# A change to a kernel

A Trainium2 kernel in Tile for eight cores. Each change is traced through the code before it is run; then its result is given, and at the end why.

## The inputs

From the reference program:

~~~python
D_MODEL = 2048
BATCH = 1
SEQ = 256
DEPTH = 2
N_A_LAYERS = max(1, DEPTH // 2)
N_B_LAYERS = DEPTH - N_A_LAYERS
S5_GROUP_CH = 16
S5_GROUPS = D_MODEL // S5_GROUP_CH
S5_STATE = 64
HEAD_DIM = 128
N_HEADS = D_MODEL // HEAD_DIM
N_KV_HEADS = 4
DILATED_PATTERNS = ((128, 1), (512, 4), (2048, 16))
N_GROUPS = len(DILATED_PATTERNS)
FFN_HIDDEN = ((8 * D_MODEL // 3 + 255) // 256) * 256
EPS = 1e-6
NEG_INF = -1e30
kernel_name = "yoco_s5_dilated_attention_hybrid"
_drawn_inputs = setup_float32
def setup_float32(seed: int = 0) -> dict:
    key = jax.random.key(0)
    ks = jax.random.split(key, 24)
    f32 = jnp.float32
    def nrm(k, shape, scale):
        return jax.random.normal(k, shape, f32) * scale
    na, nbl, D, F = N_A_LAYERS, N_B_LAYERS, D_MODEL, FFN_HIDDEN
    G, P, C = S5_GROUPS, S5_STATE, S5_GROUP_CH
    x = nrm(ks[0], (BATCH, SEQ, D), 1.0)
    n_idx = jnp.arange(P, dtype=f32)
    s5_lam_re = -0.5 + nrm(ks[1], (na, G, P), 0.01)
    s5_lam_im = math.pi * n_idx + nrm(ks[2], (na, G, P), 0.01)
    s5_log_dt = jax.random.uniform(ks[3], (na, G), f32, math.log(1e-3), math.log(1e-1))
    s5_b_re = nrm(ks[4], (na, G, P, C), (2 * C) ** -0.5)
    s5_b_im = nrm(ks[5], (na, G, P, C), (2 * C) ** -0.5)
    s5_c_re = nrm(ks[6], (na, G, C, P), (2 * P) ** -0.5)
    s5_c_im = nrm(ks[7], (na, G, C, P), (2 * P) ** -0.5)
    s5_d = nrm(ks[8], (na, D), 1.0)
    s5_w_glu = nrm(ks[9], (na, D, 2 * D), D ** -0.5)
    a_norm_mix = 1.0 + nrm(ks[10], (na, D), 0.02)
    ffn_norm = 1.0 + nrm(ks[11], (DEPTH, D), 0.02)
    ffn_w_in = nrm(ks[12], (DEPTH, D, 2 * F), D ** -0.5)
    ffn_w_out = nrm(ks[13], (DEPTH, F, D), F ** -0.5)
    b_norm_mix = 1.0 + nrm(ks[14], (nbl, D), 0.02)
    attn_w_q = nrm(ks[15], (nbl, D, N_GROUPS * N_HEADS * HEAD_DIM), D ** -0.5)
    attn_w_o = nrm(ks[16], (nbl, N_HEADS * HEAD_DIM, D), (N_HEADS * HEAD_DIM) ** -0.5)
    kv_norm = 1.0 + nrm(ks[17], (D,), 0.02)
    w_kv = nrm(ks[18], (D, 2 * N_KV_HEADS * HEAD_DIM), D ** -0.5)
    final_norm = 1.0 + nrm(ks[19], (D,), 0.02)
    return {"x": x, "s5_lam_re": s5_lam_re, "s5_lam_im": s5_lam_im, "s5_log_dt": s5_log_dt,
            "s5_b_re": s5_b_re, "s5_b_im": s5_b_im, "s5_c_re": s5_c_re, "s5_c_im": s5_c_im,
            "s5_d": s5_d, "s5_w_glu": s5_w_glu, "a_norm_mix": a_norm_mix,
            "ffn_norm": ffn_norm, "ffn_w_in": ffn_w_in, "ffn_w_out": ffn_w_out,
            "b_norm_mix": b_norm_mix, "attn_w_q": attn_w_q, "attn_w_o": attn_w_o,
            "kv_norm": kv_norm, "w_kv": w_kv, "final_norm": final_norm}
def setup_float32(seed=0):
    import zlib
    import numpy as np
    out = dict(_drawn_inputs(seed))
    spreads = {}
    factors = {'s5_lam_re': 8.0,
     's5_b_re': 3.469,
     's5_b_im': 3.482,
     's5_c_re': 3.502,
     's5_c_im': 3.472,
     'a_norm_mix': 6.004,
     'ffn_norm': 2.867,
     'b_norm_mix': 8.0,
     'kv_norm': 8.0,
     'final_norm': 2.913}
    for name, (base, spread) in spreads.items():
        noise = np.random.default_rng([zlib.crc32(name.encode()), seed]).standard_normal(out[name].shape)
        drawn = base * np.exp(spread * noise) if base else spread * noise
        out[name] = jnp.asarray(drawn.astype(out[name].dtype))
    for name, factor in factors.items():
        out[name] = (out[name] * factor).astype(out[name].dtype)
    return out
def setup_inputs():
    return {k: jnp.asarray(v).astype(jnp.bfloat16) for k, v in setup_float32(0).items()}
~~~

## The kernel

This version passes the check below. Parts that the changes do not touch are left out, as marked.

~~~python
import math
import ml_dtypes
import numpy as np
from concourse import mybir
import concourse.bass as bass
F16 = mybir.dt.float16
F32 = mybir.dt.float32
BF = mybir.dt.bfloat16
U16 = mybir.dt.uint16
ACT = mybir.ActivationFunctionType
OP = mybir.AluOpType
AX = mybir.AxisListType
C3 = ("core_a", "core_b", "hbm")
GROUPS = [list(range(8))]
EPS = 1e-6
HID = 704
# ... lines 17 to 25 stand in the diff
        "s5_b_re": (None, C3, None, None), "s5_b_im": (None, C3, None, None),
        "s5_c_re": (None, C3, None, None), "s5_c_im": (None, C3, None, None),
        "s5_d": (None, C3), "a_norm_mix": (None, C3), "ffn_norm": (None, C3),
        "final_norm": (C3,),
        "ffn_w_out": (None, C3, None), "attn_w_o": (None, None, C3),
    }
def _consts():
    p = np.arange(128)
    c16 = np.zeros((128, 400), np.float16)
    c16[:, :128] = np.eye(128)
    c16[(p + 64) % 128, 128 + p] = 1.0
    c16[:, 256:272] = (p[:, None] % 16 == np.arange(16)[None])
    c16[:, 272:400] = (p[:, None] // 16 == p[None] // 16)
    c32 = np.zeros((128, NC32), np.float32)
    c32[:, 0] = np.where(p < 64, 1.0, -1.0)
    c32[:, 1] = -0.5
    c32[:, 2] = -c32[:, 0]
    c32[:, 3] = math.pi / 2
    c32[:, 4:36] = np.arange(1, 33)[None]
    c32[:, 36:45] = np.arange(9)[None]
    c32[:, 45:54] = np.arange(9)[None] / TWO_PI
    c32[:, 54] = c32[:, 0] * TURN
# ... lines 48 to 53 stand in the diff
    for qb, kb in ((0, 0), (1, 0), (1, 1)):
        d = (128 * qb + p)[:, None] - (128 * kb + p)[None]
        for ok in ((d >= 0) & (d <= 128), (d >= 0) & (d % 4 == 0), (d >= 0) & (d % 16 == 0)):
            out.append(np.where(ok, 0.0, -1e30))
# ... lines 58 to 70 stand in the diff
        sb = es.enter_context(tc.sbuf_pool(name="sb", bufs=1))
        wk = es.enter_context(tc.sbuf_pool(name="wk", bufs=2))
        s5es = ExitStack()
        s5p = s5es.enter_context(tc.sbuf_pool(name="s5p", bufs=1))
        ps = es.enter_context(tc.psum_pool(name="ps", bufs=1))
        def mm(name, shape=(128, 512), dt=F32):
            return ps.tile(list(shape), dt, name=name, tag="mm", bufs=7)
# ... lines 78 to 116 stand in the diff
        xr = sb.tile([128, 2, 256], BF, name="xr")
        cb = sb.tile([128, 1152], BF, name="cb")
        gL = sb.tile([128, 256], BF, name="gL")
        colv = lambda ap: ap.rearrange("(k p) -> p k", p=128)
        with nc.allow_non_contiguous_dma(reason="per-partition vectors"):
            SP.dma_start(out=dsk[:], in_=colv(ins["s5_d"][0]))
        MASK = [cb[:, 0:384], cb[:, 384:1152]]
        wq_insts = []
        gate = [None, 0]
        SYNC = mybir.DependencyInfo(mybir.DependencyClass.Sync, mybir.DependencyReason.DATA)
        def wdma(out, in_, depth=3):
            d = SP.dma_start(out=out, in_=in_)
            if gate[1]:
                tc.add_manual_dep(d.ins, gate[0].ins.name, SYNC, reason="exchange first")
                gate[1] -= 1
            if len(wq_insts) >= depth:
                tc.add_manual_dep(d.ins, wq_insts[-depth].ins.name, SYNC, reason="few weight loads in flight")
            wq_insts.append(d)
        def bcast(h, ev, msg):
            with tc.collective(replica_groups=GROUPS, stream=f"half{h}", shared_outs=[ev[:]], sems=1) as cc:
                inc = cc.remote_dma_broadcast_einops(ev[:].bitcast(U16), msg.bitcast(U16), remote_sem=cc.sems[0], repeat="R p f -> S p R f")
                cc.wait_inc(cc.sems[0], inc, acquire=[ev[:]])
        def a2a(h, ev, msg):
            with tc.collective(replica_groups=GROUPS, stream=f"half{h}", shared_outs=[ev[:]], sems=1) as cc:
                inc = cc.remote_dma_broadcast_einops(ev[:], msg, remote_sem=cc.sems[0], rearrange="R p S f -> S p R f")
                cc.wait_inc(cc.sems[0], inc, acquire=[ev[:]])
        small = lambda name, n=1, dt=F32: wk.tile([128, n], dt, name=name, bufs=4)
        def rsqrt_mean(out, ss, n):
            t = wk.tile([128, n], F32, name="rst", bufs=4)
            V.tensor_scalar(t[:], ss, 1.0 / 2048, EPS, OP.mult, OP.add)
            P.tensor_tensor(out, t[:], MHALF.broadcast_to([128, n]), OP.pow)
        def exchange(parts):
            with tc.collective(replica_groups=GROUPS, shared_outs=[ev[:] for ev, _, _ in parts], sems=len(parts)) as cc:
                incs = []
                for i, (ev, msg, a) in enumerate(parts):
                    if a:
                        incs.append(cc.remote_dma_broadcast_einops(ev[:], msg, remote_sem=cc.sems[i], rearrange="R p S f -> S p R f"))
                    else:
                        incs.append(cc.remote_dma_broadcast_einops(ev[:].bitcast(U16), msg.bitcast(U16), remote_sem=cc.sems[i], repeat="R p f -> S p R f"))
                for i, (ev, _, _) in enumerate(parts):
                    cc.wait_inc(cc.sems[i], incs[i], acquire=[ev[:]])
        ET = mybir.EngineType
        stile = lambda shape, dt, name, **kw: s5p.tile(list(shape), dt, name=name, **kw)
        bc = lambda ap, ax, shape: ap.unsqueeze(ax).broadcast_to(list(shape))
        u32 = lambda ap: ap.bitcast(mybir.dt.uint32)
        def f32v(gt, name):
            o = sb.tile(list(gt.shape), F32, name=name)
            V.tensor_copy(o[:], gt[:])
            return o
        wm_ps = mm("wm_ps")
        def warm(n):
            for _ in range(n):
                T.matmul(wm_ps[:, 0:128], lhsT=I16, rhs=I16, start=True, stop=True)
        with tc.manual_schedule(engines={ET.PE, ET.Activation, ET.DVE, ET.Pool}):
            Bz = stile([128, 2, 1152], F16, "Bz")
            V.memset(Bz[:].bitcast(F32), 0.0)
            St = stile([128, 16, 33], F16, "St")
            V.memset(St[:, :, 0], 0.0)
            m8 = stile([128, 16, 32], F32, "m8")
            V.memset(m8[:, :, 0], 0.0)
            l_ps = tr("l_ps", (128, 2, 16), BF)
            for a in range(2):
                T.transpose(l_ps[:, a, :], lam[:, 2 * a:2 * a + 2, :].rearrange("g a p -> g (a p)"), IB[0:16, 0:16])
            dt_ = stile([128, 16], F32, "dt_")
            S.activation(dt_[:], ldt[:], ACT.Exp)
            LR = stile([128, 2, 16], F32, "LR")
# ... lines 183 to 198 stand in the diff
            ssl = stile([128, 1], F32, "ssl")
            junk = stile([128, 512], BF, "junk")
            gate[:] = [V.scalar_tensor_tensor(junk[:], xs[:], 1.0, xs[:], OP.mult, OP.mult, accum_out=ssl[:]), 3]
            wglu = sb.tile([128, 16, 512], BF, name="wglu")
            wg_v = ins["s5_w_glu"][0].rearrange("(k p) c -> p k c", p=128)
            for q in range(4):
                for v in range(2):
                    wdma(wglu[:, 4 * q:4 * q + 4, 256 * v:256 * v + 256],
                         wg_v[:, 4 * q:4 * q + 4, bass.ds(pid * 256 + 2048 * v, 256)])
            wdma(xr[:], ins["x"][0].rearrange("(h p) c -> p h c", h=2)[:, :, bass.ds(pid * 256, 256)])
            win = [None, None]
            def load_in(l, lo=0, hi=16):
                if lo == 0:
                    win[l] = sb.tile([128, 16, 2 * HID], BF, name=f"win{l}", tag="win")
                v = ins["ffn_w_in"][l].rearrange("(k p) c -> p k c", p=128)
                n = 1 if l else 2
                for q in range(lo, hi, n):
                    m = min(q + n, hi)
                    for u in range(2):
                        wdma(win[l][:, q:m, HID * u:HID * u + HID],
                             v[:, q:m, bass.ds(pid * HID + 5632 * u, HID)], depth=4 if l else 3)
            small_loads = [(gQ[0:16, :], ins["b_norm_mix"][0].rearrange("(k p) -> k p", p=128)),
                           (gQ[16:32, :], ins["kv_norm"][:].rearrange("(k p) -> k p", p=128))]
            small_loads += [(gF[:, l], colv(ins["ffn_norm"][l])) for l in range(2)]
            with nc.allow_non_contiguous_dma(reason="per-partition vectors"):
                for o, i in small_loads:
                    tc.add_manual_dep(SP.dma_start(out=o, in_=i).ins, wq_insts[-1].ins.name, SYNC, reason="not needed early")
            load_in(0, 0, 8)
# ... lines 227 to 241 stand in the diff
            warm(6)
            c_ps = tr("c_ps", (128, 2, 2, 128), BF)
            for w in range(2):
                for hf in range(2):
                    T.transpose(c_ps[:, w, hf, :], cn[:, hf, w:w + 2, :].rearrange("q a p -> q (a p)"), IB)
            bX = stile([128, 2, 16, 16], F16, "bX")
            cT = stile([128, 2, 16, 16], F16, "cT")
            S.copy(bX[:, 0].rearrange("p c g -> p g c"), bn[:])
# ... lines 250 to 267 stand in the diff
            V.tensor_tensor(ft[:, 2], ft[:, 2], LR[:, 1], OP.mult)
            V.tensor_tensor(ft[:, 3], ft[:, 3], ft[:, 4], OP.add)
            V.tensor_tensor(ft[:, 2], ft[:, 5], ft[:, 2], OP.subtract)
            V.tensor_tensor(f[:, 0], ft[:, 3], ft[:, 1], OP.mult)
# ... lines 272 to 351 stand in the diff
            S.preload_act_table(ACT.Gelu_apprx_tanh)
            BD = stile([128, 2, 8, 128], F16, "BD")
            ksb = stile([128, 2, 128], F16, "ksb")
            def kern(hf):
                k_ps = mm("k_ps", (128, 128))
                for g in range(8):
                    for w in range(2):
                        T.matmul(k_ps[:], lhsT=Bz[:, hf, g * 128:g * 128 + 128],
                                 rhs=ct[:, w, 0:8, :, 8 * hf + g].rearrange("p k c -> p (k c)"), start=g == 0 and w == 0, stop=False)
                T.matmul(k_ps[:, 0:16], lhsT=I16, rhs=dm[:, hf], start=False, stop=True)
                S.copy(ksb[:, hf], k_ps[:])
            def blockdiag(hf):
# ... lines 364 to 372 stand in the diff
                    T.matmul(ut_ps[:, hf, s, :], lhsT=h0n[:, s, 128 * hf:128 * hf + 128], rhs=I16, start=True, stop=True)
            uT = stile([128, 2, 128, 2], F16, "uT")
            S.copy(uT[:].rearrange("p h t s -> p h s t"), ut_ps[:])
            uTv = uT[:].rearrange("p h (j q) s -> p h j (q s)", q=4)
# ... lines 377 to 390 stand in the diff
                    T.matmul(y_pss[hf][:, :, tau:8], lhsT=BD[:, hf, tau, :], rhs=uTv[:, hf, :, 0:8 - tau],
                             start=tau == 0, stop=False, skip_group_check=True)
            intra(0)
            ys_ps = mm("ys_ps", (128, 4, 128))
            for g in range(16):
                b, gq = g // 4, g % 4
# ... lines 397 to 403 stand in the diff
            g_ps = tr("g_ps", (128, 32), BF)
            T.transpose(g_ps[:], gQ[:], IB[0:32, 0:32])
            V.tensor_copy(gN[:].rearrange("p t k -> p (t k)"), g_ps[:])
            z = stile([128, 2, 2, 128], F16, "z")
            for hf in range(2):
                y_ps = y_pss[hf]
                for hi in range(2):
                    b = 2 * hf + hi
                    for i in range(8):
                        T.matmul(y_ps[64 * hi:64 * hi + 64, :, i], lhsT=ys[:, i].rearrange("p g c -> p (g c)"),
                                 rhs=I16[:, 32 * b:32 * b + 32], start=False, stop=(i == 7 and hi == 1), skip_group_check=True)
                gate[:] = [S.activation(z[:, :, hf, :], y_ps[:].rearrange("p (h a) i -> p h (a i)", h=2), ACT.Gelu_apprx_tanh), 3]
            warm(40)
        load_in(0, 8, 13)
        evz, evx, evp, evo = {}, {}, {}, {}
        def recv(tag, n):
            return (lt if tag[0] == "q" else sb).tile([128, 8, n], F16, name="ev_" + tag, tag="ev_" + tag, bufs=1)
        for h in range(2):
            evz[h] = recv(f"c{h}", 256)
        exchange([(evz[h], z[:, h].rearrange("p k t -> p (k t)"), False) for h in range(2)])
        s5es.close()
        lt = es.enter_context(tc.sbuf_pool(name="lt", bufs=1, reuse_waits="tile"))
        def load_out(l):
            w = lt.tile([128, 6, 2048], BF, name=f"wout{l}", tag="wout")
            src = ins["ffn_w_out"][l]
            for a in range(5):
# ... lines 430 to 434 left out
        wq = lt.tile([128, 16, 3, 256], BF, name="wq")
        wkv = lt.tile([128, 16, 2, 128], BF, name="wkv")
        wo = lt.tile([128, 16, 256], BF, name="wo")
        wout = [None, None]
        def load_attn():
            wq_v = ins["attn_w_q"][0].rearrange("(k p) (g c) -> p k g c", p=128, g=3)
            wkv_v = ins["w_kv"][:].rearrange("(k p) (t c) -> p k t c", p=128, t=2)
# ... lines 442 to 448 left out
        def load_o():
            wo_v = ins["attn_w_o"][0].rearrange("(k p) c -> p k c", p=128)
            for q in range(4):
                wdma(wo[:, 4 * q:4 * q + 4, :], wo_v[:, 4 * q:4 * q + 4, :], depth=4)
        def scale_kv():
            for kt in range(16):
                S.mul(wkv[:, kt].bitcast(F16), wkv[:, kt], gN[:, 1, kt:kt + 1])
# ... lines 456 to 459 left out
        def norm_post(h, gain):
# ... lines 461 to 465 left out
            for k in range(2):
                T.transpose(t_ps[:, k, :], x16[:, 128 * k:128 * k + 128], I16)
# ... lines 468 to 477 left out
        def row_scale(ev):
            ss = small("ss")
            V.tensor_reduce(ss[:], ev[:, :, 256:258].bitcast(F32).rearrange("p r o -> p (r o)"), AX.X, OP.add)
# ... lines 481 to 488 left out
        def residual(h, p, name, last=False):
            old = xcur[h]
            if not last:
                x16s[h] = wk.tile([128, 256], F16, name="x16")
                V.tensor_tensor(x16s[h][:], p, old[:], OP.add)
            def late():
                xcur[h] = wk.tile([128, 256], F32, name=name, tag="xres", bufs=6)
                V.tensor_tensor(xcur[h][:], p, old[:], OP.add)
# ... lines 497 to 499 left out
        def glu(h, mid=nop):
            p = mm("glu_ps")
            for kt in range(16):
                T.matmul(p[:], lhsT=act_half(evz[h], kt), rhs=wglu[:, kt, :], start=kt == 0, stop=kt == 15)
# ... lines 504 to 506 left out
            S.activation(th[:], p[:, 256:512], ACT.Tanh, scale=0.5)
            t = wk.tile([128, 256], F32, name="glu_t")
            V.scalar_tensor_tensor(t[:], th[:], 1.0, p[:, 0:256], OP.add, OP.mult)
            x16 = wk.tile([128, 256], F16, name="x16")
            V.scalar_tensor_tensor(x16[:], t[:], 0.5, xr[:, h], OP.mult, OP.add)
            x16s[h] = x16
            def late():
                xcur[h] = wk.tile([128, 256], F32, name="x1", tag="xres", bufs=6)
                V.scalar_tensor_tensor(xcur[h][:], t[:], 0.5, xr[:, h], OP.mult, OP.add)
            xlate[h] = late
        a16s, aTs = {}, {}
        def a_tr(h, bi):
            c0, cw_ = CHUNKS[bi]
            t_ps = tr("a_ps", (128, 2, 128), F16)
            T.transpose(t_ps[:, 0, :], a16s[h][:, c0:c0 + 128], I16)
            if cw_ == 256:
                T.transpose(t_ps[:, 1, :], a16s[h][:, c0 + 128:c0 + 256], I16)
            else:
                for i in range(2):
                    T.transpose(t_ps[64 * i:64 * i + 64, 1, :], a16s[h][:, 640:704], I16)
            V.tensor_copy(aTs[h][:, 2 * bi:2 * bi + 2, :], t_ps[:])
        def ffn_in(h, l, ev, mids, at={}, before_last=nop):
# ... lines 529 to 532 left out
            for bi, (c0, cw_) in enumerate(CHUNKS):
                if bi == 2:
                    before_last()
                p = mm("in_ps", (128, 2, cw_))
                for kt in range(16):
                    T.matmul(p[:], lhsT=act_half(ev, kt), rhs=w[:, kt, :].rearrange("p (u c) -> p u c", u=2)[:, :, c0:c0 + cw_],
# ... lines 539 to 541 left out
                    if (bi, kt) in at:
                        at[bi, kt]()
                sg = wk.tile([128, 256], F32, name="sg")
                S.activation(sg[:, 0:cw_], p[:, 0, :], ACT.Silu, scale=r[:])
                V.scalar_tensor_tensor(a16s[h][:, c0:c0 + cw_], p[:, 1, :], r[:], sg[:, 0:cw_], OP.mult, OP.mult)
                mids[bi]()
        evc = {}
        def out_k(h, l, p, kt, start, stop):
            o, cols, hi = p
            if kt < 5:
                T.matmul(o, lhsT=aTs[h][:, kt, :], rhs=cols(wout[l][:, kt, 1024 * hi:1024 * hi + 1024]), start=start, stop=stop)
            else:
                m = slice(64 * hi, 64 * hi + 64)
                T.matmul(o, lhsT=aTs[h][m, 5, :], rhs=cols(wout[l][m, 5, 0:1024]), start=start, stop=stop)
        def ffn_out(h, l, mids, first=nop, inner=nop):
            pm = wk.tile([128, 8, 256], F16, name="pm", tag="pm")
            done = 0
            def evict(done, b, p):
                (V.tensor_copy if done == 3 else S.copy)(pm[:, 2 * b:2 * b + 2, :].rearrange("p a c -> p (a c)"), p)
                mids[done]()
            held = []
            for q in range(2):
                pp = []
                for hi in range(2):
                    pp.append((mm("out_ps")[:], lambda w: w[:, 512 * q:512 * q + 512], hi))
# ... lines 567 to 592 left out
        def ffn_sum(h):
            s_ps = mm("s_ps", (128, 256))
            for R in range(8):
                T.matmul(s_ps[:], lhsT=I16, rhs=evc[h][:, R, :], start=R == 0, stop=R == 7)
            residual(h, s_ps[:], "x2")
        def ffn_sum_v(h):
            t4 = wk.tile([128, 4, 256], F16, name="t4", bufs=1)
            V.tensor_tensor(t4[:], evc[h][:, 0:4, :], evc[h][:, 4:8, :], OP.add)
            V.tensor_tensor(t4[:, 0:2], t4[:, 0:2], t4[:, 2:4], OP.add)
            t1 = wk.tile([128, 256], F32, name="t1", bufs=1)
            def rest(last=False):
                V.tensor_tensor(t1[:], t4[:, 0], t4[:, 1], OP.add)
                residual(h, t1[:], "x2", last)
            return rest
        kT = sb.tile([128, 256], F16, name="kT")
        vv = sb.tile([128, 2, 128], F16, name="vv")
        rs, sqs, k16s, qTs, oms = {}, {}, {}, {}, {}
        att = {}
        def kv(h, ev, mid=nop, pre=nop):
# ... lines 612 to 615 left out
            kv_ps = mm("kv_ps", (128, 256))
            for kt in range(16):
                T.matmul(kv_ps[:], lhsT=act_half(ev, kt), rhs=wkv[:, kt].rearrange("p t c -> p (t c)").bitcast(F16), start=kt == 0, stop=kt == 15)
# ... lines 619 to 622 left out
            S.mul(vv[:, h, :], kv_ps[:, 128:256], r[:])
            qTs[h] = wk.tile([128, 3, 2, 128], F16, name="qT")
            oms[h] = wk.tile([128, 2, 128], F16, name="om")
        def k_tr(h):
            kt_ps = tr("kt_ps", (128, 128), F16)
            T.transpose(kt_ps[:], k16s[h][:], I16)
            V.tensor_copy(kT[:, 128 * h:128 * h + 128], kt_ps[:])
        def qproj(h, ev, g, at={}):
            q_ps = mm("q_ps", (128, 2, 128))
            for j in range(2):
                for kt in range(16):
                    T.matmul(q_ps[:, j, :], lhsT=wq[:, kt, g, 128 * j:128 * j + 128].bitcast(F16), rhs=act_half(ev, kt), start=kt == 0, stop=kt == 15)
                    if (j, kt) in at:
                        at[j, kt]()
            S.copy(qTs[h][:, g], q_ps[:])
        def scores(h, j):
            sp = []
            for b in range(h + 1):
                s_ps = mm("sc_ps", (128, 384))
                sp.append(s_ps)
                T.matmul(s_ps[:], lhsT=IB, rhs=MASK[h][:, 384 * b:384 * b + 384], start=True, stop=False, skip_group_check=True)
                for g in range(3):
                    T.matmul(s_ps[:, 128 * g:128 * g + 128], lhsT=qTs[h][:, g, j, :], rhs=kT[:, 128 * b:128 * b + 128],
# ... lines 646 to 650 left out
            if h:
                V.scalar_tensor_tensor(nb[:], nm[:, 0:1], nm[:, 1:2], sqs[h][:], OP.min, OP.mult)
            else:
                V.tensor_tensor(nb[:], nm[:], sqs[h][:], OP.mult)
            pr = wk.tile([128, 2, 384], F16, name="pr")
            l = small("l", 2)
            for b in range(h + 1):
                S.activation(pr[:, b], sp[b][:], ACT.Exp, bias=nb[:], scale=sqs[h][:], accum_out=l[:, b:b + 1])
            att[h, j] = (pr, l)
        def softmax_sum(h, j):
            pr, l = att[h, j]
            if h:
                V.tensor_tensor(l[:, 0:1], l[:, 0:1], l[:, 1:2], OP.add)
# ... lines 664 to 666 left out
            V.tensor_scalar_mul(dg[:], I16, rl[:])
            att[h, j] = (pr, dg)
        pts = {}
        def p_tr(h, j):
            pr, dg = att[h, j]
            pt_ps = mm("pt_ps", (128, 2, 128))
            for b in range(h + 1):
                for g in range(3):
                    T.matmul(pt_ps[:, b, :], lhsT=pr[:, b, 128 * g:128 * g + 128], rhs=dg[:], start=g == 0, stop=g == 2)
            pt = pts[j] = wk.tile([128, 2, 128], F16, name="pt")
            V.tensor_copy(pt[:, 0:h + 1], pt_ps[:, 0:h + 1])
        def p_v(h, j):
            o_ps = mm("o_ps", (128, 128))
            for b in range(h + 1):
                T.matmul(o_ps[:], lhsT=vv[:, b, :], rhs=pts[j][:, b, :], start=b == 0, stop=b == h)
            S.copy(oms[h][:, j, :], o_ps[:])
# ... lines 683 to 685 left out
        def wo_mm(h):
            p = mm("wo_ps", (128, 256))
            for kt in range(16):
                T.matmul(p[:], lhsT=act_half(evo[h], kt), rhs=wo[:, kt, :], start=kt == 0, stop=kt == 15)
            residual(h, p[:], "x3")
        def final_msg(x, msg, c0, n, ssq):
            sqj = wk.tile([128, 256], F32, name="sqj")
            S.activation(sqj[:, 0:n], x[:], ACT.Square, accum_out=ssq.bitcast(F32))
            V.tensor_tensor(msg[:, 0:n], x[:], gL[:, c0:c0 + n], OP.mult)
        def final_r(ssq):
            ss = small("ssf")
            V.tensor_reduce(ss[:], ssq.bitcast(F32), AX.XY, OP.add)
# ... lines 698 to 700 left out
        def final_ob(h, r, ev):
            ob = wk.tile([128, 8, 256], BF, name="ob", tag="pm")
            ov = outs[0][0, 128 * h:128 * h + 128, :].rearrange("t (r c) -> t r c", c=256)
            for i, (rs_, eng) in enumerate(((slice(5, 8), S.mul), (slice(0, 2), V.tensor_scalar_mul), (slice(2, 5), V.tensor_scalar_mul))):
                eng(ob[:, rs_], ev[:, rs_, 0:256], r[:])
                (SP if i else S).dma_start(out=ov[:, rs_], in_=ob[:, rs_])
# ... lines 707 to 711 left out
        def ffn_out_split(h, l, mid):
            pms = []
            for c in range(2):
                pm = lt.tile([128, 8, 128], F16, name="pmh", tag="pmh", bufs=2)
                parts = []
                for r0_, nr in (((0, 4), (4, 4)) if c == 0 else ((0, 4), (4, 2), (6, 2))):
                    pick = lambda w, r=r0_ % 4, nr=nr, c=c: w.rearrange("p (r c) -> p r c", c=256)[:, r:r + nr, 128 * c:128 * c + 128]
                    parts.append((r0_, nr, (mm("out_ps", (128, nr * 128))[:], pick, r0_ // 4)))
# ... lines 720 to 730 left out
                for r0_, nr, p in parts:
# ... lines 732 to 734 left out
                    (V.tensor_copy if r0_ == 4 else S.copy)(pm[:, r0_:r0_ + nr, :].rearrange("p a c -> p (a c)"), p[0])
# ... lines 736 to 738 left out
        def tail():
            fa = wk.tile([128, 258], F16, name="fmsg", tag="msg0")
            def mid():
                sum_a[0](last=True)
                final_msg(xcur[0], fa, 0, 256, fa[:, 256:258])
# ... lines 744 to 749 left out
            with tc.collective(replica_groups=GROUPS, shared_outs=[e[:] for e in (eva, evd[0], evd[1], evb)], sems=5) as cc:
                def a2a_(i, ev, msg):
                    return cc.remote_dma_broadcast_einops(ev, msg, remote_sem=cc.sems[i], rearrange="R p S f -> S p R f")
                def bc_(i, ev, msg):
                    return cc.remote_dma_broadcast_einops(ev.bitcast(U16), msg.bitcast(U16), remote_sem=cc.sems[i], repeat="R p f -> S p R f")
                def got(i, inc, ev):
                    cc.wait_inc(cc.sems[i], inc, acquire=[ev])
                sent = [(bc_(0, eva[:], fa[:]), eva), (a2a_(1, evd[0][:], pms[0][:]), evd[0]), (a2a_(2, evd[1][:], pms[1][:]), evd[1])]
                for i, (inc, ev) in enumerate(sent):
                    got(i, inc, ev[:])
                incs = []
                for c in range(2):
                    s_ps = mm("s_ps", (128, 128))
                    T.matmul(s_ps[:], lhsT=I16, rhs=x16s[1][:, 128 * c:128 * c + 128], start=True, stop=False)
                    for R in range(8):
                        T.matmul(s_ps[:], lhsT=I16, rhs=evd[c][:, R, :], start=False, stop=R == 7)
                    if c == 0:
                        warm(8)
                    V.tensor_tensor(fb[c][:, 0:128], s_ps[:], gL[:, 128 * c:128 * c + 128], OP.mult)
                    sqj = wk.tile([128, 256], F32, name="sqj")
                    S.activation(sqj[:, 0:128], s_ps[:], ACT.Square, scale=2048.0 ** -0.5, accum_out=ssq[:, c:c + 1])
                    if c == 0:
                        V.tensor_scalar_add(ssq[:, 0:1], ssq[:, 0:1], EPS / 8)
# ... lines 773 to 776 left out
                for c, (inc, cols) in enumerate(incs):
# ... lines 778 to 780 left out
            V.tensor_reduce(ss[:], evb[:, :, 256:260].bitcast(F32), AX.XY, OP.add)
            rb = wk.tile([128, 1], F32, name="r", bufs=6)
            P.tensor_tensor(rb[:], ss[:], MHALF, OP.pow)
            final_ob(1, rb, evb)
        with tc.manual_schedule(engines={ET.PE, ET.Activation, ET.DVE, ET.Pool}):
# ... lines 786 to 788 left out
            ffn_in(0, 0, ex[0], [nop, nop, nop], at={(0, 4): send(1, gF32[:, 0])})
# ... lines 790 to 792 left out
            def load_l1():
                load_in(1, 0, 3)
                wdma(cb[:], nc.inline_tensor(cbn, name="cbn")[:])
                wdma(gL[:], ins["final_norm"][:].partition_broadcast(128))
# ... lines 797 to 804 left out
            qproj(0, ex[0], 1, at={(0, 12): send(1, None)})
            qproj(0, ex[0], 2)
            kv(1, ex[1], mid=lambda: (scores(0, 0), scores(0, 1), softmax_sum(0, 0), softmax_sum(0, 1)))
            qproj(1, ex[1], 0, at={(0, 8): lambda: p_tr(0, 0), (1, 0): lambda: p_tr(0, 1), (1, 5): lambda: p_v(0, 0),
# ... lines 809 to 812 left out
            qproj(1, ex[1], 2, at={(0, 9): send(0, gF32[:, 1])})
# ... lines 814 to 816 left out
            ffn_in(0, 1, ex[0], [nop, nop, nop],
                   at={(0, 7): lambda: (softmax_sum(1, 0), softmax_sum(1, 1), p_tr(1, 0)), (0, 10): lambda: (p_tr(1, 1), p_v(1, 0)),
# ... lines 819 to 821 left out
~~~

## The check

Each version is built for the chip and then run in the instruction-level simulator with its race detector on. The run must end, and the outputs must be finite and agree with the reference within bounds. A version can fail by a data race, a semaphore race, a deadlock, NaN or inf, wrong values, a read of memory that it has not written, or a refusal by the build. The simulator fills memory that was never written with NaN and refuses most reads of bytes that still belong to an earlier tile. Tile gives a tile its slot at its first write; tiles of one tag take their slots in the order in which the code first writes them, while other ready work may be reordered; a deadlock over slots is found when the kernel is built.

## Change 1, to the kernel above

~~~diff
--- before.py
+++ after.py
@@ -17,9 +17,8 @@
 CHUNKS = ((0, 256), (256, 256), (512, 192))
 TWO_PI = 2.0 * math.pi
 MAGIC = 12582912.0
-NC32 = 58
+NC32 = 60
 TURN = 6.2831845
-CB0 = 400 + 2 * NC32
 def input_shard_spec():
     return {
         "s5_lam_re": (None, C3, None), "s5_lam_im": (None, C3, None), "s5_log_dt": (None, C3),
@@ -48,6 +47,8 @@
     c32[:, 55] = -c32[:, 54]
     c32[:, 56] = (p // 4) % 2 == 0
     c32[:, 57] = (p // 4) % 2 == 1
+    c32[:, 58] = MAGIC
+    c32[:, 59] = -MAGIC
     sel = np.zeros((128, 240))
     sel[p, 112 + p // 8] = 1.0
     out = []
@@ -58,13 +59,12 @@
     bf = lambda a: a.astype(ml_dtypes.bfloat16)
     pb = np.zeros((128, 128))
     pb[(p + 64) % 128, p] = 1.0
-    words = [c16.view(np.uint16), np.ascontiguousarray(c32).view(np.uint16), bf(np.eye(128)).view(np.uint16), bf(pb).view(np.uint16),
-             bf(sel).view(np.uint16)]
-    return np.ascontiguousarray(np.concatenate(words, axis=1)), bf(np.concatenate(out, axis=1))
+    cat = lambda *w: np.ascontiguousarray(np.concatenate([a.view(np.uint16) for a in w], axis=1))
+    return cat(np.ascontiguousarray(c32), bf(np.eye(128))), cat(c16, bf(pb), bf(sel)), bf(np.concatenate(out, axis=1))
 def kernel(tc, ins, outs):
     nc = tc.nc
     V, S, P, T, SP = nc.vector, nc.scalar, nc.gpsimd, nc.tensor, nc.sync
-    c16n, cbn = _consts()
+    c32n, c16n, cbn = _consts()
     from contextlib import ExitStack
     es = ExitStack()
     with es:
@@ -78,39 +78,42 @@
         def tr(name, shape=(128, 1024), dt=F16):
             return ps.tile(list(shape), dt, name=name, tag="tr", bufs=1)
         pid = SP.partition_id()
-        cw = sb.tile([128, c16n.shape[1]], U16, name="cw")
-        SP.dma_start(out=cw[:], in_=nc.inline_tensor(c16n, name="c16n")[:])
+        S.preload_act_table(ACT.Exp)
         lam = s5p.tile([16, 4, 64], BF, name="lam")
-        S.dma_start(out=lam[:, 0:2, :], in_=ins["s5_lam_re"][0].unsqueeze(1).broadcast_to([16, 2, 64]))
+        SP.dma_start(out=lam[:, 0:2, :], in_=ins["s5_lam_re"][0].unsqueeze(1).broadcast_to([16, 2, 64]))
         SP.dma_start(out=lam[:, 2:4, :], in_=ins["s5_lam_im"][0].unsqueeze(1).broadcast_to([16, 2, 64]))
         ldt = s5p.tile([128, 16], BF, name="ldt")
-        S.dma_start(out=ldt[:], in_=ins["s5_log_dt"][0].partition_broadcast(128))
-        S.preload_act_table(ACT.Exp)
+        SP.dma_start(out=ldt[:], in_=ins["s5_log_dt"][0].partition_broadcast(128))
+        cv = sb.tile([128, c32n.shape[1]], U16, name="cv")
+        SP.dma_start(out=cv[:], in_=nc.inline_tensor(c32n, name="c32n")[:])
+        cw = sb.tile([128, c16n.shape[1]], U16, name="cw")
         I16 = cw[:, 0:128].bitcast(F16)
         PERM = cw[:, 128:256].bitcast(F16)
         M16 = cw[:, 256:272].bitcast(F16)
         GMC = cw[:, 272:400].bitcast(F16)
-        c32 = cw[:, 400:400 + 2 * NC32].bitcast(F32)
-        IB = cw[:, CB0:CB0 + 128].bitcast(BF)
-        PERMB = cw[:, CB0 + 128:CB0 + 256].bitcast(BF)
+        c32 = cv[:, 0:2 * NC32].bitcast(F32)
+        IB = cv[:, 2 * NC32:2 * NC32 + 128].bitcast(BF)
+        PERMB = cw[:, 400:528].bitcast(BF)
         SGN, MHALF, NSGN, HPI = (c32[:, i:i + 1] for i in range(4))
         JT = c32[:, 4:36]
         KV, KT = c32[:, 36:45], c32[:, 45:54]
+        MAGB, NMAGB = c32[:, 58:59], c32[:, 59:60]
         SGNT, NSGNT, PAR = c32[:, 54:55], c32[:, 55:56], c32[:, 56:58]
-        SEL = cw[:, CB0 + 256:CB0 + 496].bitcast(BF)
+        SEL = cw[:, 528:768].bitcast(BF)
         xs = s5p.tile([128, 512], BF, name="xs")
         SP.dma_start(out=xs[:], in_=ins["x"][0][bass.ds(pid * 32, 32), :].rearrange("t (q c) -> (t q) c", q=4))
+        SP.dma_start(out=cw[:], in_=nc.inline_tensor(c16n, name="c16n")[:])
         xv = ins["x"][0].rearrange("(p s) c -> p s c", s=2)
         xo = s5p.tile([128, 2, 256], BF, name="xo")
         bn = s5p.tile([128, 16, 16], BF, name="bn")
         P.dma_start(out=bn[0:64], in_=ins["s5_b_re"][0].rearrange("g p c -> p g c"))
         P.dma_start(out=bn[64:128], in_=ins["s5_b_im"][0].rearrange("g p c -> p g c"))
         cn = s5p.tile([128, 2, 3, 64], BF, name="cn")
-        for i, n in enumerate(("re", "im", "re")):
-            SP.dma_start(out=cn[:, :, i], in_=ins["s5_c_" + n][0].rearrange("(h g) c p -> (g c) h p", h=2))
         SP.dma_start(out=xo[:], in_=xv[:, :, bass.ds(pid * 256, 256)])
         gA = s5p.tile([128, 256], BF, name="gA")
         SP.dma_start(out=gA[:], in_=ins["a_norm_mix"][0].partition_broadcast(128))
+        for i, n in enumerate(("re", "im", "re")):
+            SP.dma_start(out=cn[:, :, i], in_=ins["s5_c_" + n][0].rearrange("(h g) c p -> (g c) h p", h=2))
         dsk = s5p.tile([128, 2], BF, name="dsk")
         gF = sb.tile([128, 2, 2], BF, name="gF")
         gQ = s5p.tile([32, 128], BF, name="gQ")
@@ -183,16 +186,20 @@
             V.tensor_copy(LR[:], l_ps[:])
             la = stile([128, 2, 16], F32, "la")
             V.tensor_tensor(la[:], LR[:], bc(dt_[:], 1, (128, 2, 16)), OP.mult)
-            E = stile([128, 2, 9, 16], F32, "E")
-            for ri in (1, 0):
-                V.tensor_tensor(E[:, ri], bc(la[:, ri], 1, (128, 9, 16)), bc(KT if ri else KV, 2, (128, 9, 16)), OP.mult)
             mag = stile([128, 9, 16], F32, "mag")
-            S.activation(mag[:], E[:, 0], ACT.Exp)
+            V.memset(mag[:, 0], 1.0)
+            S.activation(mag[:, 1], la[:, 0], ACT.Exp)
+            S.preload_act_table(ACT.Sin)
+            E = stile([128, 9, 16], F32, "E")
+            V.tensor_tensor(E[:], bc(la[:, 1], 1, (128, 9, 16)), bc(KT, 2, (128, 9, 16)), OP.mult)
             ang = stile([128, 2, 9, 16], F32, "ang")
             at = stile([128, 9, 16], F32, "at")
-            V.tensor_scalar(at[:], E[:, 1], MAGIC, MAGIC, OP.add, OP.subtract)
-            V.tensor_tensor(ang[:, 0], E[:, 1], at[:], OP.subtract)
+            V.tensor_scalar(at[:], E[:], MAGIC, MAGIC, OP.add, OP.subtract)
+            V.tensor_tensor(mag[:, 2], mag[:, 1], mag[:, 1], OP.mult)
+            V.tensor_tensor(ang[:, 0], E[:], at[:], OP.subtract)
+            V.tensor_tensor(mag[:, 3:5], mag[:, 1:3], bc(mag[:, 2], 1, (128, 2, 16)), OP.mult)
             V.tensor_scalar(u32(ang[:, 1]), u32(ang[:, 0]), 0x7FFFFFFF, None, OP.bitwise_and)
+            V.tensor_tensor(mag[:, 5:9], mag[:, 1:5], bc(mag[:, 4], 1, (128, 4, 16)), OP.mult)
             sc = stile([128, 2, 9, 16], F32, "sc")
             S.activation(sc[:, 1], ang[:, 0], ACT.Sin, scale=TURN)
             S.activation(sc[:, 0], ang[:, 1], ACT.Sin, scale=-TURN, bias=HPI)
@@ -227,15 +234,18 @@
             ph = stile([128, 2, 16, 32], F32, "ph")
             pht = stile([128, 16, 32], F32, "pht")
             ssa = stile([128, 8, 1], F32, "ssa")
+            P.tensor_tensor(ph[:, 1], bc(ang[:, 0, 8], 2, (128, 16, 32)), bc(JT, 1, (128, 16, 32)), OP.mult)
             exchange([(ssa, ssl[:], False)])
-            P.tensor_tensor(ph[:, 1], bc(ang[:, 0, 8], 2, (128, 16, 32)), bc(JT, 1, (128, 16, 32)), OP.mult)
+            xg = stile([128, 2, 256], F32, "xg")
+            P.tensor_tensor(xg[:], xo[:], bc(gA[:], 1, (128, 2, 256)), OP.mult)
+            S.activation(pht[:], ph[:, 1], ACT.Identity, bias=MAGB)
+            S.activation(pht[:], pht[:], ACT.Identity, bias=NMAGB)
+            P.tensor_tensor(ph[:, 0], ph[:, 1], pht[:], OP.subtract)
             ft = stile([128, 6, 16], F32, "ft")
             V.tensor_tensor(ft[:, 0], LR[:, 0], LR[:, 0], OP.mult)
             V.tensor_tensor(ft[:, 1], LR[:, 1], LR[:, 1], OP.mult)
             V.tensor_tensor(ft[:, 0], ft[:, 0], ft[:, 1], OP.add)
             V.reciprocal(ft[:, 1], ft[:, 0])
-            xg = stile([128, 2, 256], F32, "xg")
-            V.tensor_tensor(xg[:], xo[:], bc(gA[:], 1, (128, 2, 256)), OP.mult)
             warm(12)
             bs_ps = mm("bs_ps", (128, 256))
             T.matmul(bs_ps[:], lhsT=PERMB, rhs=bn[:].rearrange("p g c -> p (g c)"), start=True, stop=True)
@@ -250,18 +260,17 @@
             PW = stile([128, 2, 9, 16], F32, "PW")
             sse = stile([128, 2, 8], F32, "sse")
             sst = stile([128, 2, 2, 8], BF, "sst")
-            V.tensor_tensor(sse[:], bc(ssa[:].rearrange("p r o -> p (r o)"), 1, (128, 2, 8)), bc(PAR, 2, (128, 2, 8)), OP.mult)
             V.tensor_tensor(PW[:], sc[:], bc(mag[:], 1, (128, 2, 9, 16)), OP.mult)
-            V.tensor_copy(sst[:, 0], sse[:])
             S.copy(cT[:].rearrange("p w c g -> p w g c"), c_ps[:].rearrange("p w h (g c) -> p w (h g) c", c=16))
             PC = stile([128, 2, 9, 16], F16, "PC")
             S.mul(PC[:, 1], PW[:, 1], -1.0)
             S.copy(bX[:, 1].rearrange("p c g -> p g c"), bs_ps[:].rearrange("p (g c) -> p g c", c=16))
             S.mul(PC[:, 0], PW[:, 0], SGN)
-            S.copy(m8[:, :, 1:32], bc(mag[:, 8], 2, (128, 16, 31)))
+            S.activation(ph[:, 1], ph[:, 0], ACT.Abs)
+            PH = stile([128, 3, 16, 32], F16, "PH")
+            S.activation(PH[:, 2], ph[:, 0], ACT.Sin, scale=NSGNT)
             f = stile([128, 4, 16], F32, "f")
             V.tensor_scalar_add(ft[:, 2], PW[:, 0, 1], -1.0)
-            V.tensor_tensor(sst[:, 1], sse[:], sst[:, 0], OP.subtract)
             V.tensor_tensor(ft[:, 4], PW[:, 1, 1], LR[:, 1], OP.mult)
             V.tensor_tensor(ft[:, 3], ft[:, 2], LR[:, 0], OP.mult)
             V.tensor_tensor(ft[:, 5], PW[:, 1, 1], LR[:, 0], OP.mult)
@@ -272,80 +281,82 @@
             V.tensor_tensor(f[:, 1], ft[:, 2], ft[:, 1], OP.mult)
             V.tensor_scalar_mul(f[:, 3], f[:, 0], NSGN)
             V.tensor_scalar_mul(f[:, 2], f[:, 1], NSGN)
+            rtc = stile([128, 2, 2], F32, "rtc")
+            rt = stile([128, 2], F32, "rt")
+            r0 = stile([128, 2], F32, "r0")
+            fa = stile([128, 2, 2, 8, 16], F32, "fa")
+            V.tensor_tensor(fa[:, 0], PW[:, :, 0:8], bc(f[:, 0:2], 2, (128, 2, 8, 16)), OP.mult)
+            V.tensor_tensor(fa[:, 1], PW[:, :, 0:8], bc(f[:, 2:4], 2, (128, 2, 8, 16)), OP.mult)
+            PF = stile([128, 2, 8, 16], F16, "PF")
+            V.tensor_tensor(PF[:, 0], fa[:, 0, 0], fa[:, 0, 1], OP.subtract)
+            V.tensor_tensor(PF[:, 1], fa[:, 1, 0], fa[:, 1, 1], OP.add)
+            V.tensor_tensor(sse[:], bc(ssa[:].rearrange("p r o -> p (r o)"), 1, (128, 2, 8)), bc(PAR, 2, (128, 2, 8)), OP.mult)
+            V.tensor_copy(sst[:, 0], sse[:])
+            V.tensor_tensor(sst[:, 1], sse[:], sst[:, 0], OP.subtract)
             warm(24)
             ss_ps = tr("ss_ps", (128, 2, 2), F32)
             for R in range(8):
                 T.matmul(ss_ps[:], lhsT=SEL[:, 112 - 16 * R:240 - 16 * R], rhs=sst[:, :, :, R], start=R == 0, stop=R == 7)
-            rtc = stile([128, 2, 2], F32, "rtc")
-            rt = stile([128, 2], F32, "rt")
-            fa = stile([128, 2, 2, 8, 16], F32, "fa")
-            V.tensor_tensor(fa[:, 0], PW[:, :, 0:8], bc(f[:, 0:2], 2, (128, 2, 8, 16)), OP.mult)
-            V.tensor_copy(rtc[:], ss_ps[:])
-            V.tensor_tensor(fa[:, 1], PW[:, :, 0:8], bc(f[:, 2:4], 2, (128, 2, 8, 16)), OP.mult)
-            V.tensor_tensor(rt[:], rtc[:, 0], rtc[:, 1], OP.add)
-            PF = stile([128, 2, 8, 16], F16, "PF")
-            V.tensor_tensor(PF[:, 0], fa[:, 0, 0], fa[:, 0, 1], OP.subtract)
-            V.tensor_scalar(rt[:], rt[:], 1.0 / 2048, EPS, OP.mult, OP.add)
-            V.tensor_tensor(PF[:, 1], fa[:, 1, 0], fa[:, 1, 1], OP.add)
-            r0 = stile([128, 2], F32, "r0")
             ct = stile([128, 2, 9, 16, 16], F16, "ct")
             bt = stile([128, 2, 8, 16, 16], F16, "bt")
             def b_part(gh, w):
                 gs = slice(8 * gh, 8 * gh + 8)
                 V.tensor_tensor(bt[:, w, :, :, gs], bc(bX[:, w, :, gs], 1, (128, 8, 16, 8)), bc(PF[:, w, :, gs], 2, (128, 8, 16, 8)), OP.mult)
+            def ct_part(eng, w, k0, k1):
+                n = k1 - k0
+                eng.tensor_tensor(ct[:, w, k0:k1], bc(cT[:, w], 1, (128, n, 16, 16)), bc(PC[:, w, k0:k1], 2, (128, n, 16, 16)), OP.mult)
             b_part(0, 0)
+            V.tensor_copy(rtc[:], ss_ps[:])
+            V.tensor_tensor(rt[:], rtc[:, 0], rtc[:, 1], OP.add)
+            V.tensor_scalar(rt[:], rt[:], 1.0 / 2048, EPS, OP.mult, OP.add)
             b_part(0, 1)
             b_part(1, 0)
             b_part(1, 1)
-            P.tensor_tensor(ct[:, 1, 0:4], bc(cT[:, 1], 1, (128, 4, 16, 16)), bc(PC[:, 1, 0:4], 2, (128, 4, 16, 16)), OP.mult)
+            ct_part(P, 1, 0, 2)
             P.tensor_tensor(r0[:], rt[:], MHALF.broadcast_to([128, 2]), OP.pow)
-            P.tensor_tensor(ct[:, 1, 4:9], bc(cT[:, 1], 1, (128, 5, 16, 16)), bc(PC[:, 1, 4:9], 2, (128, 5, 16, 16)), OP.mult)
+            ct_part(P, 1, 2, 9)
             h0 = stile([128, 16, 2, 16], F16, "h0")
             for s in range(2):
-                V.tensor_scalar_mul(h0[:, :, 1 - s, :], xg[:, s, :].rearrange("p (g c) -> p g c", c=16), r0[:, s:s + 1])
-            V.tensor_scalar(pht[:], ph[:, 1], MAGIC, MAGIC, OP.add, OP.subtract)
-            V.tensor_tensor(ph[:, 0], ph[:, 1], pht[:], OP.subtract)
-            for hf in range(2):
-                gs = slice(8 * hf, 8 * hf + 8)
-                V.tensor_tensor(Bz[:, hf].rearrange("p (a b) -> p a b", b=144)[:, :, 0:16],
-                                bt[:, 0, 0, :, gs].rearrange("p c g -> p g c"), bt[:, 1, 0, :, gs].rearrange("p c g -> p g c"), OP.add)
-            dm = stile([128, 2, 16], F16, "dm")
-            V.tensor_tensor(dm[:], bc(M16, 1, (128, 2, 16)), bc(dsk[:], 2, (128, 2, 16)), OP.mult)
+                S.mul(h0[:, :, 1 - s, :], xg[:, s, :].rearrange("p (g c) -> p g c", c=16), r0[:, s:s + 1])
             BmT = stile([128, 16, 128], F16, "BmT")
             warm(20)
-            for q in range(4):
+            def b_tr(q):
                 b_ps = mm("b_ps", (128, 4, 128))
                 for g in range(4):
                     for w in range(2):
                         T.matmul(b_ps[:, g, :], lhsT=bt[:, w, :, :, 4 * q + g].rearrange("p k c -> p (k c)"), rhs=I16, start=w == 0, stop=w == 1)
                 S.copy(BmT[:, 4 * q:4 * q + 4, :], b_ps[:])
+            b_tr(0)
+            b_tr(1)
             u_ps = mm("u_ps", (128, 16, 32))
             for g in range(16):
                 for q in range(4):
                     T.matmul(u_ps[32 * (3 - q):32 * (3 - q) + 32, g, :], lhsT=h0[:, g].rearrange("p s c -> p (s c)"), rhs=I16[:, q::4],
                              start=True, stop=True)
+            S.activation(PH[:, 0], ph[:, 1], ACT.Sin, scale=-TURN, bias=HPI)
+            b_tr(2)
+            b_tr(3)
             warm(14)
+            for hf in range(2):
+                gs = slice(8 * hf, 8 * hf + 8)
+                V.tensor_tensor(Bz[:, hf].rearrange("p (a b) -> p a b", b=144)[:, :, 0:16],
+                                bt[:, 0, 0, :, gs].rearrange("p c g -> p g c"), bt[:, 1, 0, :, gs].rearrange("p c g -> p g c"), OP.add)
             U = stile([128, 16, 32], F16, "U")
             V.tensor_copy(U[:], u_ps[:])
-            V.tensor_scalar(u32(ph[:, 1]), u32(ph[:, 0]), 0x7FFFFFFF, None, OP.bitwise_and)
-            PH = stile([128, 3, 16, 32], F16, "PH")
-            S.activation(PH[:, 2], ph[:, 0], ACT.Sin, scale=NSGNT)
-            S.activation(PH[:, 0], ph[:, 1], ACT.Sin, scale=-TURN, bias=HPI)
+            dm = stile([128, 2, 16], F16, "dm")
+            V.tensor_tensor(dm[:], bc(M16, 1, (128, 2, 16)), bc(dsk[:], 2, (128, 2, 16)), OP.mult)
+            ct_part(V, 0, 0, 9)
             S.activation(PH[:, 1], ph[:, 0], ACT.Sin, scale=SGNT)
-            P.tensor_tensor(ct[:, 0, 0:5], bc(cT[:, 0], 1, (128, 5, 16, 16)), bc(PC[:, 0, 0:5], 2, (128, 5, 16, 16)), OP.mult)
+            S.copy(m8[:, :, 1:32], bc(mag[:, 8], 2, (128, 16, 31)))
             v_ps = mm("v_ps", (128, 16, 32))
             for g in range(16):
                 T.matmul(v_ps[:, g, :], lhsT=BmT[:, g, :], rhs=U[:, g, :], start=True, stop=True)
             va = stile([128, 2, 16, 32], F16, "va")
             V.tensor_tensor(va[:, 1], v_ps[:], PH[:, 2], OP.mult)
             V.tensor_tensor(va[:, 0], v_ps[:], PH[:, 0], OP.mult)
-            warm(14)
-            d_ps = mm("d_ps")
-            for i, w in ((1, PERM), (0, I16)):
-                T.matmul(d_ps[:], lhsT=w, rhs=va[:, i].rearrange("p g j -> p (g j)"), start=i == 1, stop=i == 0)
-            V.tensor_tensor(ct[:, 0, 5:9], bc(cT[:, 0], 1, (128, 4, 16, 16)), bc(PC[:, 0, 5:9], 2, (128, 4, 16, 16)), OP.mult)
             Cp = stile([128, 8, 16, 16], F16, "Cp")
-            P.tensor_tensor(Cp[:, 0:5], ct[:, 0, 1:6], ct[:, 1, 1:6], OP.add)
+            for k0 in (0, 4):
+                P.tensor_tensor(Cp[:, k0:k0 + 4], ct[:, 0, k0 + 1:k0 + 5], ct[:, 1, k0 + 1:k0 + 5], OP.add)
             h0n = stile([128, 2, 256], F16, "h0n")
             for s in range(2):
                 S.mul(h0n[:, s, :], xg[:, s, :], r0[:, s:s + 1])
@@ -364,9 +375,13 @@
                 V.tensor_tensor(BD[:, hf].rearrange("p t (g c) -> p t g c", c=16),
                                 bc(ksb[:, hf].rearrange("p (t c) -> p t c", c=16), 2, (128, 8, 8, 16)),
                                 bc(GMC.rearrange("p (g c) -> p g c", c=16), 1, (128, 8, 8, 16)), OP.mult)
+            kern(0)
+            d_ps = mm("d_ps")
+            for i, w in ((1, PERM), (0, I16)):
+                T.matmul(d_ps[:], lhsT=w, rhs=va[:, i].rearrange("p g j -> p (g j)"), start=i == 1, stop=i == 0)
             w16 = stile([128, 16, 32], F16, "w16")
             V.tensor_tensor_scan(w16[:].rearrange("p g j -> p (g j)"), m8[:].rearrange("p g j -> p (g j)"), d_ps[:], 0.0, OP.mult, OP.add)
-            kern(0)
+            kern(1)
             ut_ps = mm("ut_ps", (128, 2, 2, 128))
             for hf in range(2):
                 for s in range(2):
@@ -377,14 +392,12 @@
             we = stile([128, 2, 16, 32], F16, "we")
             V.tensor_tensor(we[:, 0], w16[:], PH[:, 0], OP.mult)
             V.tensor_tensor(we[:, 1], w16[:], PH[:, 1], OP.mult)
-            V.tensor_tensor(Cp[:, 5:8], ct[:, 0, 6:9], ct[:, 1, 6:9], OP.add)
             blockdiag(0)
+            blockdiag(1)
             st_ps = mm("st_ps", (128, 16, 32))
             for i, w in enumerate((I16, PERM)):
                 T.matmul(st_ps[:], lhsT=w, rhs=we[:, i], start=i == 0, stop=i == 1)
             S.copy(St[:, :, 1:33], st_ps[:])
-            kern(1)
-            blockdiag(1)
             y_pss = [mm("y_ps", (128, 32, 8)) for _ in range(2)]
             def intra(hf):
                 for tau in range(8):
@@ -397,7 +410,7 @@
                 T.matmul(ys_ps[32 * b:32 * b + 32, gq, :], lhsT=St[:, g, 0:32],
                          rhs=Cp[:, :, :, g].rearrange("p k c -> p (k c)"), start=True, stop=True)
             ys = stile([128, 8, 4, 16], F16, "ys")
-            V.tensor_copy(ys[:].rearrange("p i g c -> p g i c"), ys_ps[:].rearrange("p g (i c) -> p g i c", c=16))
+            S.copy(ys[:].rearrange("p i g c -> p g i c"), ys_ps[:].rearrange("p g (i c) -> p g i c", c=16))
             intra(1)
             gF32 = f32v(gF, "gF32")
             gN = sb.tile([128, 2, 16], F32, name="gN")
~~~

### Trace

1. The diff in order.
 - Constants: `NC32` 58 to 60, `CB0` removed, columns 58 and 59 hold `MAGIC` and `-MAGIC`. `_consts` returns three arrays.
 - Prologue: `cw` splits into `cv` and `cw`. The `lam` and `ldt` loads move from S to SP; the `cw` and `cn` loads move later.
 - Powers: `mag` comes from products; `E` loses an axis.
 - Phases: `ph[:, 1]` precedes `exchange`; `xg` moves to Pool; rounding moves to S with `MAGB`/`NMAGB`; the absolute value becomes `ACT.Abs`; two `PH` parts move earlier.
 - Statistics: `sse`/`sst` move after `PF`; `rtc`/`rt` move after the first `b_part`.
 - `ct` is resplit; `h0` goes to S; `b_tr` interleaves with `u_ps`; `Bz`, `dm` and `m8` move later.
 - `kern(0)` and `kern(1)` move around `d_ps`; `Cp` is all on Pool; `ys` is copied on S.

2. Constant layout. `cat(c32, bf(eye))` is 2*60 + 128 = 248 U16 columns; `IB = cv[:, 120:248]` fits exactly. `cat(c16, bf(pb), bf(sel))` is 400 + 128 + 240 = 768; `PERMB` is 400:528 and `SEL` 528:768. `SEL`'s slices run from `112 - 16*R` to `240 - 16*R`: R=0 gives 112:240, R=3 64:192, R=7 0:128, all inside 240. Every c32 column used exists, and `MAGIC` = 1.5*2^23 is exact in fp32. Per partition 2024 bytes become 1536 + 496 = 2032, negligible growth.

3. Is `cw` read before it is written? Its views are made before the DMA, but they only describe access; the write `SP.dma_start(out=cw[:], ...)` precedes the scheduled block, where `warm` and the first matmuls read `I16`. `cv` is written before `l_ps` reads `IB`. `cn` is written before the `c_ps` transposes. The printed lines use `CB0` only where it was replaced.

4. Powers. `mag[:, 0]` is 1 and `mag[:, 1]` is exp(la). Then `mag[:, 2]` = m^2. `mag[:, 3:5] = mag[:, 1:3] * mag[:, 2]` gives m^3 and m^4. `mag[:, 5:9] = mag[:, 1:5] * mag[:, 4]` gives m^5 to m^8. All nine rows are written, source and destination never overlap, and the broadcast shapes (2,16) and (4,16) match. `PW` reads all nine afterwards.

5. Angle. `E` is now (9,16) and holds `la[:, 1] * KT` in turns. Both readers use `E[:]`, and no other use is left in this section. `ang` is unchanged in value.

6. Does rounding on ScalarE still round? The Trainium skill's ScalarE page gives `func(scale * in + bias)` with one rounding in fp32. The first Identity writes x + MAGIC into F32 `pht`; |x| is at most 0.5*32 = 16, so the stored value is an integer above 2^23. The second adds -MAGIC exactly. The bias operands are `[128,1]` F32 in SBUF, a legal form. `ph[:, 0]` is then the residue in [-0.5, 0.5]. Sin sees at most 6.2831845*0.5, just below pi, and the other form stays within pi/2 of zero.

7. Does `S.activation(ph[:, 1], ph[:, 0], ACT.Abs)` destroy something still wanted? Earlier readers of `ph[:, 1]` are the first Identity on S and Pool's subtract. The latter produces `ph[:, 0]`, which Abs itself waits for, so both readers have finished. Afterwards `PH[:, 0]` wants the absolute value. `PH[:, 2]` and `PH[:, 1]` read `ph[:, 0]`, which nobody rewrites.

8. Engine cycles in the fixed order. S: Identity waits for Pool's `ph[:, 1]`, issued ahead of `exchange`. Pool's subtract waits for S's second Identity. `ssl` is produced by an earlier V instruction that needs only `xs`, so each core's send can go out whatever its receive does. Later, S's `h0` waits for Pool's `r0`, which waits for V's `rt`, PE's `ss_ps` and V's `sst`; `sst` needs `ssa`, and `ss_ps` needs only that and `SEL`. Each edge runs from earlier to later in the code, so no circle forms. Pool's `ct_part(P, 1, 0, 2)` ahead of `r0` needs `PC[:, 1]` and `cT`, already issued on S.

9. PSUM slots. Tag `tr` has one: `l_ps` is read into `LR`, `c_ps` into `cT`, `ss_ps` into `rtc`, then `g_ps`. Each reader stands before the next writer. Tag `mm` has seven, one kept by `wm_ps`. `bs_ps` is read into `bX`. During `b_tr(2)` and `b_tr(3)`, `u_ps` and one or two `b_ps` are live. From `v_ps` on, `va` reads it before `k_ps` is written; `d_ps` is read by the scan before `kern(1)`; then come `ut_ps`, `st_ps`, `y_ps`, `ys_ps` and the second `y_ps`. At no point are more than about four awaiting a later reader, so six rotating slots suffice. Seven banks plus one make eight, and each tile fits 2 KiB.

10. Could the moved copies collide in a bank? `ys` moves from V to S and reads `ys_ps`, while PE next writes the second `y_ps`, a separate tile. Live tiles do not share a bank, and Tile orders accesses within one. The output view has three free dimensions, legal for S.

11. Coverage of `ct` and `Cp`. Pool writes `ct[:, 1]` 0:2 and 2:9; V writes `ct[:, 0]` 0:9. `Cp` 0:4 takes 1:5 and 4:8 takes 5:9, the eight columns the `ys_ps` matmuls read. `kern` reads `ct[:, w, 0:8]`, all written above its call, as are `Bz`'s diagonal blocks and `dm`. `ksb` halves are filled before `blockdiag(0)` and `blockdiag(1)`.

12. `m8`. The copy of columns 1:32 now follows `PH[:, 1]` and precedes the scan; column 0 was zeroed at the start. Nothing else reads `m8` between.

13. Operand rules. Pool touches only SBUF in `xg`, `ph`, `ct` and `Cp`, respecting the Trainium skill's PSUM rule that GpSimd cannot reach PSUM. `xg` is (2,256) from BF inputs to F32. `S.mul` of `h0` takes `r0[:, s:s+1]` as a per-partition scale, and h0's two halves (1-s = 1, 0) are both written before the `u_ps` matmuls. `d_ps` keeps start on the first matmul (i=1) and stop on the second.

14. Weighing. No printed line leaves an unwritten read, a missing order or a changed formula. The riskiest new access is the Abs over `ph[:, 1]`, closed by `P.tensor_tensor(ph[:, 0], ph[:, 1], pht[:], OP.subtract)`, whose result Abs must await. The remaining doubt is builder behaviour for the Identity and Abs forms. The forecast is that the version should pass.

Verdict before the run: it passes the check (chance of passing: 88 in 100).

### Result

The version passed the check.

## Why change 1 passed

A near version read memory that it had not written, or went out of bounds:

~~~text
concourse.bass_interp.WorkerFailure: Worker process crashed during simulation: 1 (exit code 1), 2 (exit code 1), 3 (exit code 1), 4 (exit code 1), 5 (exit code 1), 6 (exit code 1), 7 (exit code 1), 8 (exit code 1)
Worker 1 raised RuntimeError: Attempt to read data for sbuf tensor sst_248 (id: 45) accessed memory that's uninitialized
(The other workers' errors are in this exception's `raised`, and on stderr.)
~~~

From that version to this one:

~~~diff
--- before.py
+++ after.py
@@ -282,8 +282,4 @@
             V.tensor_scalar_mul(f[:, 3], f[:, 0], NSGN)
             V.tensor_scalar_mul(f[:, 2], f[:, 1], NSGN)
-            warm(24)
-            ss_ps = tr("ss_ps", (128, 2, 2), F32)
-            for R in range(8):
-                T.matmul(ss_ps[:], lhsT=SEL[:, 112 - 16 * R:240 - 16 * R], rhs=sst[:, :, :, R], start=R == 0, stop=R == 7)
             rtc = stile([128, 2, 2], F32, "rtc")
             rt = stile([128, 2], F32, "rt")
@@ -298,4 +294,8 @@
             V.tensor_copy(sst[:, 0], sse[:])
             V.tensor_tensor(sst[:, 1], sse[:], sst[:, 0], OP.subtract)
+            warm(24)
+            ss_ps = tr("ss_ps", (128, 2, 2), F32)
+            for R in range(8):
+                T.matmul(ss_ps[:], lhsT=SEL[:, 112 - 16 * R:240 - 16 * R], rhs=sst[:, :, :, R], start=R == 0, stop=R == 7)
             ct = stile([128, 2, 9, 16, 16], F16, "ct")
             bt = stile([128, 2, 8, 16, 16], F16, "bt")
~~~

The likeliest place to break was the statistics chain that the change moves. It takes `sse` and both `sst` writes out of their old place and puts them after `PF`, so the matmuls that read `sst` had to move as well. In the passing version they stand after `V.tensor_tensor(sst[:, 1], sse[:], sst[:, 0], OP.subtract)`, with only `warm(24)` and the `ss_ps` allocation between. Each read `rhs=sst[:, :, :, R]` covers both halves of `sst`, so it depends on that line and on `V.tensor_copy(sst[:, 0], sse[:])`.

The near version differs only in where `warm(24)`, `ss_ps` and its loop stand: ahead of the `rtc` allocation, before either `sst` write. Its message, "sbuf tensor sst_248 (id: 45) accessed memory that's uninitialized", names that tensor. The message names no instruction; likely the reader is the first `ss_ps` matmul.

The deciding rule rests on the code's order together with that message: dependencies follow the order in which accesses are written, so a read written before every write of its tile has no producer to wait for. In the kernel before the change, both `sst` writes already stood above the matmuls.

On a chip. No chip run of this version is shown, and a pass in the simulator leaves that open.

The trace in hindsight. The forecast was right. Step 8 came nearest to the deciding line with "`ss_ps` needs only that and `SEL`" and edges from "earlier to later in the code", which does put `sst` before `ss_ps`, but it treated the chain as a matter of cycles and did not name the fault of a read that stands above its writes. Its "only" is false: `ss_ps` also needs the single `tr` slot, which `c_ps` holds until the `cT` copy reads it. Step 9's "`va` reads it before `k_ps` is written" is false as an execution order: `kern(0)` reads `Bz`, `ct`, `I16` and `dm`, and nothing makes PE await `va`; separate slots protect `v_ps`. Its "`d_ps` is read by the scan before `kern(1)`" is false in the same way: `kern(1)` reads nothing that the scan writes, so PE need not await the scan. Step 1's "The `lam` and `ldt` loads move from S to SP" is too wide: only `lam[:, 0:2, :]` and `ldt` move, and `lam[:, 2:4, :]` was on SP already. Step 14 named the `Abs` overwrite as the riskiest access instead. The pass settles, for the build and the simulator, its doubt about the Identity and Abs forms.

To carry over. When a change moves the writes of a tile later within a scheduled block, list every reader of that tile and check that each still stands after all the writes it covers.
